# A change to a kernel

A Trainium2 kernel in raw Bass. Each change is traced through the code before it is run; then its result is given, and at the end why.

## The inputs

From the reference program:

~~~python
D_MODEL = 1024
BATCH = 1
SEQ = 512
DEPTH = 1
HEAD_DIM = 64
A_HEADS = 6
A_BRANCHES = ((128, 1), (512, 4), (2048, 16))
B_HEADS = 4
B_KEY_DIM = 32
B_VAL_DIM = 64
B_GATE_RANK = 16
B_GATE_TAU = 16.0
B_CHUNK = 16
C_HEADS = 6
C_BLOCK = 256
C_TOPK = 3
C_QCHUNK = 16
REL_BUCKETS = 32
REL_MAX_DIST = 2048
D_FF = 4 * D_MODEL
EPS = 1e-6
NEG_INF = -1e30
A_WIDTH = A_HEADS * HEAD_DIM
B_QK = B_HEADS * B_KEY_DIM
B_WIDTH = B_HEADS * B_VAL_DIM
C_WIDTH = C_HEADS * HEAD_DIM
MIX_WIDTH = A_WIDTH + B_WIDTH + C_WIDTH
IN_SIZES = (A_WIDTH, A_WIDTH, A_WIDTH, B_QK, B_QK, B_WIDTH, B_WIDTH, B_GATE_RANK, C_WIDTH, C_WIDTH, C_WIDTH)
IN_WIDTH = sum(IN_SIZES)
DEPTH_2 = 2
GRID_W = 64
CTX_LEN = 256
MLA_HEADS = 8
QK_NOPE = 64
QK_ROPE = 32
V_HEAD = 64
Q_LORA = 384
KV_LORA = 256
AXIS_ROPE = QK_ROPE // 2
ROPE_BASE = 10000.0
Q_BLOCK = 128
FNET_GROUPS = 4
FNET_GROUP_W = 64
FNET_W = FNET_GROUPS * FNET_GROUP_W
HYENA_W = 256
HYENA_CONV = 3
FILTER_EMB = 33
FILTER_ORDER = 64
OFF_Q = 0
def setup_inputs(seed=0):
    out = dict(first_inputs(seed))
    for name, value in second_inputs(seed + 1).items():
        if name != "x":
            out[name + "_2"] = value
    return out
def setup_inputs(seed=0):
    import zlib
    import numpy as np
    out = dict(_drawn_inputs(seed))
    spreads = {}
    factors = {'norm1_w': 3.53,
     'gla_b_a': 3.81,
     'gla_norm_w': 8.0,
     'norm2_w': 3.112,
     'final_norm_w': 2.7,
     'ctx_2': 4.752,
     'norm1_g_2': 3.416,
     'q_norm_g_2': 8.0,
     'kv_norm_g_2': 8.0,
     'hy_conv_b_2': 8.0,
     'hy_b1_2': 7.602,
     'hy_freq_2': 8.0,
     'hy_b2_2': 5.654,
     'norm2_g_2': 4.334}
    for name, (base, spread) in spreads.items():
        noise = np.random.default_rng([zlib.crc32(name.encode()), seed]).standard_normal(out[name].shape)
        drawn = base * np.exp(spread * noise) if base else spread * noise
        out[name] = __import__('jax').numpy.asarray(drawn.astype(out[name].dtype))
    for name, factor in factors.items():
        out[name] = (out[name] * factor).astype(out[name].dtype)
    return out
~~~

## The kernel

This version passes the check below. Parts that the changes do not touch are left out, as marked.

~~~python
import math
from contextlib import ExitStack
import numpy as np
import concourse.bass as bass
from concourse import mybir
F32 = mybir.dt.float32
F32R = mybir.dt.float32r
ALU = mybir.AluOpType
ACT = mybir.ActivationFunctionType
AX = mybir.AxisListType
P = 128
D = 1024
KT = D // P
S = 512
SC = 256
T2 = S + SC
# ... lines 17 to 26 left out
NOPE, ROPE = 64, 32
QL, KVL = 384, 256
HY = 256
SLOT = 1024
RING = 5
SPLIT_RING = 4
AHEAD = 2
GROUP = 4
# ... lines 35 to 100 left out
        lo, hi = math.log(1e-2) / 1.5, math.log(1e-2) / 0.3
# ... lines 102 to 128 left out
class Lane:
    def __init__(self, sem):
        self.sem, self.count, self.queue, self.seen = sem, 0, [], {}
    def wait(self, *after):
        for mark in marks(after):
            sem, value = mark
            if self.seen.get(id(sem), 0) < value:
                self.seen[id(sem)] = value
                self.queue.append(lambda eng, sem=sem, value=value: eng.wait_ge(sem, value))
    def issue(self, instruction, *after, signal=True):
        self.wait(*after)
        if signal:
            self.count += 1
            self.queue.append(lambda eng: instruction(eng).then_inc(self.sem, 1))
        else:
            self.queue.append(instruction)
        return (self.sem, self.count)
    def dma(self, sem, total, instruction, *after):
        self.wait(*after)
        self.queue.append(lambda eng: instruction(eng).then_inc(sem, 16))
        return (sem, total)
    def now(self):
        return (self.sem, self.count) if self.count else None
    def run(self, eng):
        for instruction in self.queue:
# ... lines 154 to 162 left out
def build(nc, dr, out_t, at, order):
    plan = at
    with ExitStack() as top:
        def sem(name):
            return top.enter_context(nc.semaphore(name))
        pe, dve, act, pool, sp = (Lane(sem(n)) for n in ("pe_step", "dve_step", "act_step", "pool_step", "sp_step"))
        lanes = [pe, dve, act, pool]
        holes = [[nc.sbuf_base + 31 & ~31, nc.sbuf_usable_end & ~31, []]]
        def sb(scope, name, shape, dtype=F32, high=False):
            size = 4 * int(np.prod(shape[1:])) + 31 & ~31
            got = next((h for h in (holes[::-1] if high else holes) if h[1] - h[0] >= size), None)
            if got is None:
                raise MemoryError(f"{name} {size}: {[(h[0], h[1] - h[0]) for h in holes]}")
            at, since = got[1] - size if high else got[0], got[2]
            got[0 if not high else 1] += -size if high else size
            if got[0] == got[1]:
                holes.remove(got)
            for lane in lanes:
                lane.wait(since)
            scope.callback(give_back, at, size)
            return nc.alloc_sbuf_tensor_at(name, shape, dtype, offset=at)
        def give_back(at, size):
# ... lines 185 to 188 left out
            while i + 1 < len(holes):
                a, b = holes[i], holes[i + 1]
                if a[1] == b[0]:
# ... lines 192 to 195 left out
                    holes[i:i + 2] = [[a[0], b[1], list(latest.values())]]
                else:
                    i += 1
        def fence():
            all_now = [lane.now() for lane in lanes]
            for lane in lanes:
                lane.wait(all_now)
# ... lines 203 to 208 stand in the diff
        MOD = sb(top, "modulation", [P, 2, 2, 48])
        GS = sb(top, "gain_scale", [P, 2, 2, 2, KT])
        gain_12 = sb(top, "gain_of_both_norms", [P, KT])
        rs = sb(top, "row_stats", [P, 12])
        psum = top.enter_context(nc.psum_tensor("psum", [P, 8, 512], F32))
        def vec(name, i=0, rows=P):
            return vecs[0:rows, VEC[name][0] + i:VEC[name][0] + i + 1]
        ring_sem = [sem(f"ring_{i}") for i in range(RING)]
# ... lines 217 to 220 left out
        split_free = [None] * SPLIT_RING
        split_mark, split_of = {}, {}
        n_split, n_split_used = [0], [0]
        def queue_loads(upto):
            while queued[0] <= upto and queued[0] < len(used if order is None else order):
# ... lines 226 to 228 left out
                name, index, width, _ = (used if order is None else order)[i]
                src = dr[name][index] if width == SLOT else dr[name][index][:, 0:width]
                landed_at[i] = dma(sp, ring_sem[i % RING], 16 * (i // RING + 1), ring[:, i % RING, 0:width], src,
                                   ring_free.get(i - RING))
                queued[0] += 1
        def load(name, index, width=SLOT, split=False):
# ... lines 235 to 242 left out
        def split_ahead(upto):
            while n_split[0] <= upto and n_split[0] < len(used if order is None else order):
                i = n_split[0]
                name, index, width, split = order[i] if order is not None else used[i]
                if split:
# ... lines 248 to 254 left out
                    hi = act.issue(lambda eng, k=k, src=src, width=width: eng.copy(WS[:, k, 0, 0:width], src),
                                   landed_at[i], split_free[k])
                    lo = v_tt(WS[:, k, 1, 0:width], src, WS[:, k, 0, 0:width].bitcast(F32), ALU.subtract, hi, split_free[k],
# ... lines 258 to 260 left out
                    n_split_used[0] += 1
                n_split[0] += 1
        def load_split(name, index, width=SLOT):
            i, _ = load(name, index, width, True)
            split_ahead(i + AHEAD if order is not None else i)
# ... lines 266 to 274 stand in the diff
                next_bank["one" if n == 2 else "pair"] = (b + n) % 8 if n == 2 else (b // 2 + 1) % 4
            return b
        def bank(b, w=512, n=1):
            if n == 1:
                return psum[:, b, 0:w]
            return psum[:, b:b + 2, :].rearrange("p b w -> p (b w)")[:, 0:w]
        def mm(out, lhsT, rhs, start, stop, *after, signal=False):
            return pe.issue(lambda eng: eng.matmul(out, lhsT, rhs, start=start, stop=stop), *after, signal=signal)
        side = [0]
        def copy(out, in_, *after):
            side[0] += 1
            if side[0] % 2:
                return act.issue(lambda eng: eng.copy(out, in_), *after)
            return dve.issue(lambda eng: eng.tensor_copy(out, in_), *after)
        def v_tt(out, a, b, op, *after, lane=None):
            return (lane or dve).issue(lambda eng: eng.tensor_tensor(out, a, b, op), *after)
        def v_ts(out, a, s1, s2, op0, op1, *after, lane=None):
            if s2 is None:
                return (lane or dve).issue(lambda eng: eng.tensor_scalar(out, a, s1, None, op0), *after)
            return (lane or dve).issue(lambda eng: eng.tensor_scalar(out, a, s1, s2, op0, op1), *after)
        def v_stt(out, a, s, b, op0, op1, *after):
            return dve.issue(lambda eng: eng.scalar_tensor_tensor(out=out, in0=a, scalar=s, in1=b, op0=op0, op1=op1), *after)
        def fn(out, in_, f, *after, **kw):
            return act.issue(lambda eng: eng.activation(out, in_, f, **kw), *after)
# ... lines 299 to 302 left out
        def neg_rowmax(out, in_, *after):
            return dve.issue(lambda eng: eng.tensor_reduce(out, in_, AX.X, ALU.max, negate=True), *after)
        def turn(out, in_, *after, signal=True):
            return pe.issue(lambda eng: eng.transpose(out, in_, C["ident"][:, :]), *after, signal=signal)
        def copy_on(lane, out, in_, *after):
            if lane is act:
                return act.issue(lambda eng: eng.copy(out, in_), *after)
            return lane.issue(lambda eng: eng.tensor_copy(out, in_), *after)
        def scan(out, decay, add, *after):
            return dve.issue(lambda eng: eng.tensor_tensor_scan(out, decay, add, 0.0, ALU.mult, ALU.add), *after)
        def dot(scratch, a, b, out, *after):
            return dve.issue(lambda eng: eng.tensor_tensor_reduce(out=scratch, in0=a, in1=b, scale=1.0, scalar=0.0,
                                                                  op0=ALU.mult, op1=ALU.add, accum_out=out), *after)
        def dma(lane, sem_, total, dst, src, *after):
            return lane.dma(sem_, total, lambda eng: eng.dma_start(dst, src), *after)
        X1, XB = [(0, S)], [(0, S), (S, T2)]
        got = {name: [sem("inputs_" + name), 0] for name in ("first", "rest", "strips", "context")}
# ... lines 320 to 326 stand in the diff
        small = {}
        for name, rows, cols in (("rel_bias", REL_BUCKETS, A_HEADS + C_HEADS), ("w_a2", B_RANK, P),
                                 ("fw1", 33, 128), ("fw2", 64, 128), ("fw3", 64, 1024)):
            small[name] = sb(top, "s_" + name, [P, cols])
            fetch(small[name][0:rows, :], dr[name])
        for n in C:
            if n not in ("ident", "ones"):
                loaded = fetch(C[n][:, :], dr["c_" + n])
        for lane in lanes:
# ... lines 336 to 349 left out
        def column_sums(sums):
            b, c = take(1), 0
            for s_ in sums:
                nt = (s_.hi - s_.lo) // P
# ... lines 354 to 360 left out
        def on_all_partitions(out, values, diagonal, *after):
            nt = values.shape[1]
# ... lines 363 to 368 left out
        def inverse_narrow(sums, n):
            b, m, nt = column_sums([sums])
# ... lines 371 to 373 left out
        def inverse_spread(nt, m):
            b = take(2)
            return b, on_all_partitions(bank(b, nt * P, 2), rs[:, 0:nt], SQ[:, 1, 0:nt * P], m, bank_free[b], bank_free[b + 1])
        def inverse(sums, n):
            return inverse_spread(*inverse_narrow(sums, n))
        def all_squares(src, nt, ranges, ready):
            sums = SquareSum(ranges)
            for t in range(nt):
                sums.add(src(t), ready[t] if isinstance(ready, list) else ready)
            return sums
        def normed(spread, src, dst, nt, ranges, gain):
            b, ready = spread
            out = []
            for t in range(nt):
                ms = []
                for r, (a, z) in enumerate(ranges):
                    ms.append(v_stt(dst(t)[:, a:z], src(t)[:, a:z], gain(t, r), bank(b + r, z - a), ALU.mult, ALU.mult, ready))
                out.append(ms)
            bank_free[b] = bank_free[b + 1] = ms
# ... lines 393 to 416 stand in the diff
            out = []
            for t in range(KT):
                m = copy_on(act, HS[:, 0, t, lo:hi], MIX[:, t, lo:hi])
                out.append(v_tt(HS[:, 1, t, lo:hi], MIX[:, t, lo:hi], HS[:, 0, t, lo:hi].bitcast(F32), ALU.subtract, m,
                                lane=pool if t % 2 else dve))
            return out
        def products(b, ranges, w_hi, w_lo, x, k, n, ready, signal):
            for w, part in ((w_hi, 0), (w_hi, 1), (w_lo, 0)):
                for r, (lo, hi) in enumerate(ranges):
                    m = mm(psum[:, b + r, 0:hi - lo], w, x(part, k, lo, hi), k == 0 and w is w_hi and part == 0,
# ... lines 427 to 445 stand in the diff
                G = sb(scope, f"hidden_{layer}", [P, 2, 2 * GROUP, width], F32R)
                act_tmp = sb(scope, f"hidden_tmp_{layer}", [P, 2, width])
                g_ready, g_read, tmp_read = {}, [None] * (2 * GROUP), [None, None]
# ... lines 449 to 467 stand in the diff
                        for i in range(2):
                            b = take(2)
                            for j in range(GROUP):
                                f = g * GROUP + j
                                k = f % (2 * GROUP)
                                w = WS[:, slot, :, (i * GROUP + j) * P:(i * GROUP + j + 1) * P]
                                last = products(b, ranges, w[:, 0, :], w[:, 1, :], lambda part, _, a, z, k=k: G[:, part, k, a:z], j, GROUP,
                                                [ready, g_ready[f]], j == GROUP - 1)
                            ms = []
                            for r, (a, z) in enumerate(ranges):
                                x, ps = X[:, m + i, a:z], psum[:, b + r, 0:z - a]
# ... lines 479 to 483 left out
                            if g == NGROUP - 1:
                                sums.add(X[:, m + i, :], ms)
                                if gained is not None:
                                    gained[0].add(X[:, m + i, :], ms, gained[1](m + i))
                        split_free[slot] = last
                        next(work, None)
                        if m % 4 == 0:
                            next(work, None)
                    for j in range(GROUP):
# ... lines 493 to 499 stand in the diff
                for _ in work:
                    pass
            return sums
# ... lines 503 to 509 stand in the diff
            items = [(u, i) for u, unit in enumerate(units) for i in range(len(unit[1]))]
            info = [dict() for _ in items]
            pt_read = [None] * NPT
            pt_done = {}
            def logits(n):
                u, i = items[n]
                head, qs, k0 = units[u]
                q0, w = qs[i]
                if heads is not None:
# ... lines 519 to 528 left out
            def exps(n):
# ... lines 530 to 532 left out
                free = info[n - NP]["pt"] if n >= NP else None
                if strip_of is not None:
                    m = v_stt(Pb[:, j, 0:w], s, scale, strip_of(d["head"], d["q0"], w), ALU.mult, ALU.add, d["logits"], free,
                              strips[0][d["head"]])
                    if items[n][1] == 3:
                        strips[1][d["head"]] = m
                        if d["head"] + 2 < 6:
                            strips[2](d["head"] + 2)
                    bank_free[d["bank"]] = m
# ... lines 542 to 550 stand in the diff
            def diag(n):
                d = info[n]
                j = n % NP
                m = recip(st[:, j, 3:4], st[:, j, 1:2], d["exp"])
                d["prob"] = fn(Pb[:, j, 0:d["w"]], Pb[:, j, 0:d["w"]], ACT.Identity, m, scale=st[:, j, 3:4])
            def turn_p(n):
                u, i = items[n]
                d = info[n]
                j = n % NP
                nk = d["w"] // P
                col = d["q0"] - units[u][1][0][0]
                last = None
                for g in range(0, nk, 4):
                    b = take(1, "turn")
                    gn = min(4, nk - g)
                    for t in range(gn):
                        last = turn(psum[:, b, t * P:(t + 1) * P], Pb[:, j, (g + t) * P:(g + t + 1) * P],
                                    d["prob"], bank_free[b] if t == 0 else None, signal=t == gn - 1)
                    m = copy(PT[:, u % NPT, g:g + gn, col:col + P], psum[:, b, 0:gn * P].rearrange("p (t q) -> p t q", q=P),
                             last, pt_read[u % NPT] if i == 0 else None)
# ... lines 571 to 578 stand in the diff
                wq = P * len(qs)
                nk = max(w for _, w in qs) // P
                r0 = 64 * (head % 2)
                for t in range(nk):
                    first = next(i for i, (_, w) in enumerate(qs) if w > t * P) * P
                    m = mm(psum[r0:r0 + DH, b, first:wq], v_of(head, k0 // P + t), PT[:, u % NPT, t, first:wq],
# ... lines 585 to 590 stand in the diff
                if 0 <= n + AHEAD_E < len(items):
                    exps(n + AHEAD_E)
                if 0 <= n + 1 < len(items):
                    diag(n + 1)
# ... lines 595 to 600 stand in the diff
        mod_cond = sem("mod_cond")
        ready_mod = {}
        cond_of = lambda v: X[:, 4 * v:4 * v + 4, S:T2]
        mod_conditions = [0]
        mod_loads = [0]
        def modulation(scope, tag, tiles_of):
            junk = sb(scope, "mod_scratch" + tag, [P, 4, D // 4])
            mod_ring = sb(scope, "mod_ring" + tag, [P, 2, 4, D // 4])
# ... lines 609 to 623 left out
            first = mod_loads[0]
            def fetch_tile(i):
# ... lines 626 to 628 left out
                return dma(pool, mod_sem[k], 16 * ((first + i) // 2 + 1), mod_ring[:, k, :, :],
                           dr["w_mod"][l, t].rearrange("p (t c) -> p t c", t=4), read[k])
            landed = {0: fetch_tile(0)}
            for i, (l, t) in enumerate(tiles_of):
# ... lines 633 to 642 left out
                for v in range(2):
                    n = 48 if l == 0 or v == 0 else 16
                    m = v_tt(MOD[:, l, v, 0:n], MOD[:, l, v, 0:n], vecs[:, b0:b0 + n], ALU.add, m)
                    for w in range(2):
                        if l == 1 and v == 1 and w == 1:
                            continue
                        n0 = VEC[f"n{w + 1}_{l}"][0]
                        sc = 24 * w + 8
                        m = v_stt(GS[:, l, w, v, :], MOD[:, l, v, sc:sc + 8], 1.0, vecs[:, n0:n0 + 8], ALU.add, ALU.mult, m)
        block1 = ExitStack()
        V = sb(block1, "values", [P, S // P, D])
        B_ = sb(block1, "gla_in", [P, 5, S])
        qk = [ExitStack(), ExitStack()]
# ... lines 656 to 662 stand in the diff
            def f(ps, a, z, mark):
                m = copy(dst, ps, mark)
                proj.append(m)
                return m
            return f
        NH = A_HEADS + C_HEADS
        ROWS = nc.dram_tensor("bias_scratch", [NH, STRIP], F32, kind="Internal").ap()
        STRIPS = nc.dram_tensor("strip_scratch", [NH, P, S], F32, kind="Internal").ap()
        strip_saved = [None, None]
        def make_strips(scope):
            s_rows = sem("bias_rows_saved")
            s_raw = [sem("strip_raw_0"), sem("strip_raw_1")]
            s_saved = [sem("strip_saved_0"), sem("strip_saved_1")]
# ... lines 676 to 702 left out
            for h in range(NH):
# ... lines 704 to 707 left out
                b = take(1)
                flipped[k] = mm(bank(b), flip[:, :], raw[:, k, :], True, True, loaded_raw[h], bank_free[b], signal=True)
                m = copy(out[:, k, :], bank(b), flipped[k], strip_saved[k])
                bank_free[b] = m
                strip_saved[k] = dma(pool, s_saved[k], 16 * (h // 2 + 1), STRIPS[h], out[:, k, :], m)
        dsts = [QK[0][:, i, :] for i in range(6)] + [B_[:, i, :] for i in range(4)] + [QK[1][:, i, :] for i in range(6)]
        beside = ExitStack()
        strips_made = make_strips(beside)
# ... lines 716 to 728 stand in the diff
                slot, ready = load_split("w_v1", (half, s))
                for j in range(2):
                    k = 2 * s + j
                    for part, w in ((0, 0), (1, 0), (0, 1)):
                        for t in range(4):
                            m = mm(bank(bs[t]), HS[:, part, k, t * P:(t + 1) * P], WS[:, slot, w, j * 512:(j + 1) * 512],
                                   k == 0 and part + w == 0, k == KT - 1 and w == 1, ready,
                                   bank_free[bs[t]] if k == 0 and part + w == 0 else None, signal=(j == 1 and t == 3 and w == 1))
                split_free[slot] = m
# ... lines 738 to 744 left out
        for _ in strips_made:
            pass
        for _ in modulated:
            pass
        for lane in lanes:
# ... lines 750 to 755 left out
        s_strip = [sem("strip_load_0"), sem("strip_load_1")]
# ... lines 757 to 830 left out
        with ExitStack() as scope:
# ... lines 832 to 883 left out
            work = states()
            p_read, e_read, acc_done = [None, None], [None, None], [None, None]
            ready = {}
# ... lines 887 to 921 left out
            for pr in range(2):
                sq, inv = E_[:, pr, :], D1[:, pr, :]
# ... lines 924 to 928 left out
                m = v_ts(inv, bank(b), EPS, None, ALU.add, None, m, pool.now())
                bank_free[b] = m
                m = fn(inv, inv, ACT.Sqrt, m)
                m = recip(inv, inv, m)
                m = v_stt(inv, inv, vec("gla_norm", pr), ACC[:, pr, :], ALU.mult, ALU.mult, m)
                gla[f"out_{pr}"] = v_tt(H[:, 3 + pr, 0:S], (la, e1)[pr][:, :], inv, ALU.mult, gate_r[pr], m)
        front.close()
        block1.close()
        with ExitStack() as tail:
# ... lines 938 to 949 stand in the diff
            squares_2 = sb(tail, "squares_with_gain", [P, 2, S])
            sums_gained = SquareSum(X1, squares_2)
            context_sums = []
            def beside_mlp(scope):
                yield from modulation(scope, "_b", [(0, t) for t in range(MOD_FIRST, 48)] + [(1, t) for t in range(48)])
                act.wait(dve.now())
                landed = fetch(X[:, :, S:T2], dr["ctx_t"], "context")
                for _ in range(3):
                    yield
                context_sums.append(SquareSum([(S, T2)]))
                for t in range(KT):
# ... lines 961 to 967 stand in the diff
            m1 = inverse_root(rs[:, 0:4], m1)
            m2 = v_tt(rs[:, 4:8], psum[:, b, 4:8], rs[:, 0:4], ALU.mult, m1)
            m2 = v_tt(rs[:, 4:8], rs[:, 4:8], rs[:, 0:4], ALU.mult, m2)
            m2 = v_ts(rs[:, 4:8], rs[:, 4:8], 1.0 / D, EPS, ALU.mult, ALU.add, m2)
            m = v_ts(rs[:, 8:10], psum[:, b, 8:10], 1.0 / D, EPS, ALU.mult, ALU.add, m)
            bank_free[b] = m
            m = inverse_root(rs[:, 4:10], [m, m2])
            m = v_tt(rs[:, 4:8], rs[:, 4:8], rs[:, 0:4], ALU.mult, m)
            b = take(2)
# ... lines 977 to 982 left out
        filter_sem = [sem("filter_saved_0"), sem("filter_saved_1")]
        filter_saves = [0]
        s_filter = sem("filter_load")
        filter_loads = [0]
        def make_filters(scope, l, streams, norms):
# ... lines 988 to 992 left out
            for si, (lo, hi, nm) in enumerate(streams):
                L = hi - lo
                nt = L // P
# ... lines 996 to 1008 left out
                slot, landed = load("tables", plan["emb_" + nm][0], L)
# ... lines 1010 to 1021 left out
                for t0 in range(0, nt, 2):
                    slot, landed = load("tables", plan["decay_" + nm][0] + t0 // 2)
                    for t in (t0, t0 + 1):
# ... lines 1025 to 1034 left out
                        saved[j] = dma(pool, filter_sem[j], 16 * ((filter_saves[0] + 1) // 2), FILTERS[l][nm][:, t], both[:, j], u1, u2)
# ... lines 1036 to 1052 left out
        for l in range(2):
            last_layer = l == 1
            RG = X1 if last_layer else XB
# ... lines 1056 to 1058 left out
            LAT = sb(layer, f"latents_{l}", [P, 5, T2])
            KR = sb(layer, f"k_rope_{l}", [P, T2])
            norms = sb(layer, f"filter_norms_{l}", [P, 2, 2])
            tmp = SQ
# ... lines 1063 to 1066 left out
            HS = sb(norm_in, f"normed_in_{l}", [P, 2, KT, T2], F32R)
            filters_made = {}
            gain = (lambda t, r: gain_12[:, t:t + 1] if r == 0 else GS[:, 0, 0, 1, t:t + 1]) if l == 0 else (
                lambda t, r: GS[:, 1, 0, r, t:t + 1])
            spread = (both_spread[0], [both_spread[1], final_ready, gain_both]) if l == 0 else inverse(sums, D)
            h_ready = normed_split(spread, HS, XB, gain, lambda t, r: MOD[:, l, r, t:t + 1])
            proj = []
            def keep2(dst):
                def f(ps, a, z, mark):
                    m = copy(dst[:, a:z], ps, mark)
                    proj.append(m)
                    return m
# ... lines 1079 to 1084 left out
            def kr_out(ps, a, z, mark):
                if a == 0:
                    m, m1 = rotated(KR[64:96, a:z], ps, a, [mark, h_ready])
                    proj.append(m)
                    return m
                m = copy(KR[64:96, a:z], ps[64:96], mark)
                proj.append(m)
                return m
            x_of = lambda part, k, a, z: HS[:, part, k, a:z]
            beside = ExitStack()
            filters = make_filters(beside, l, streams, norms)
            next(filters)
# ... lines 1097 to 1104 stand in the diff
                    bank_free[final_bank] = m
                else:
                    next(filters, None)
            for _ in filters:
                pass
            for lane in lanes:
                lane.wait(proj, list(filters_made.values()))
# ... lines 1112 to 1114 left out
            H = sb(mix2, f"mix_2_{l}", [P, KT, T2], high=True)
# ... lines 1116 to 1118 left out
            def short_conv(i):
                m = fn(U[:, i, 0:hi_all], HU[:, i, 0:hi_all], ACT.Identity, bias=vecs[:, cb + i:cb + i + 1],
                       scale=vecs[:, cw + 6 + i:cw + 7 + i])
# ... lines 1122 to 1129 left out
                z_ready[i] = v_tt(Z(i)[:, 0:hi_all], Z(i)[:, 0:hi_all], U[:, 4 + i, 0:hi_all], ALU.mult, m)
            lat_q = lambda t: LAT[:, t, :]
            lat_kv = lambda t: LAT[:, 3 + t, :]
            narrow = [None]
            made_norm = {}
# ... lines 1135 to 1141 stand in the diff
                made_norm["kv"] = normed(inverse_spread(*narrow[0]), lat_kv, lat_kv, 2, XB, lambda t, r: vec(f"kvn_{l}", t))
            def to_narrow(n):
                def f():
                    narrow[0] = inverse_narrow(narrow[0], n)
                return f
            conv = lambda i: lambda: short_conv(i)
            z_of = lambda i: lambda: make_z(i)
            with ExitStack() as scope:
                A_ = sb(scope, f"fourier_mid_{l}", [P, T2 // P, 512])
# ... lines 1151 to 1158 left out
                def over_tokens(lo, hi, nm, works):
                    b = take(2)
                    i0, n_rows, wid = plan["fourier_" + nm]
                    L = hi - lo
                    nt = L // P
                    for t in range(nt):
                        slot, landed = load("tables", i0 + t, wid)
# ... lines 1166 to 1194 left out
            def make_values(ts):
                slot, landed = load("w_uv", l)
# ... lines 1197 to 1204 left out
            with ExitStack() as one:
# ... lines 1206 to 1257 left out
                def back(si, lo, hi, nm, y_done):
                    L = hi - lo
# ... lines 1260 to 1283 left out
                else:
# ... lines 1285 to 1287 left out
                    y_done, _ = multiply_spectra(*streams[1])
# ... lines 1289 to 1291 left out
            with ExitStack() as scope:
# ... lines 1293 to 1295 left out
                def make_pair(p):
# ... lines 1297 to 1299 left out
                    slot, landed = load("w_uq", (l, p), 2 * 3 * P)
                    for h in heads:
                        free = logits_done.get(h - 3)
# ... lines 1303 to 1317 left out
                    slot, landed = load("w_uk", (l, p), 2 * P)
# ... lines 1319 to 1332 left out
                units = []
                for h in range(MH):
                    units.append((h, [(P * i, T2) for i in range(4)], 0))
                    if not last_layer:
                        units.append((h, [(S + P * i, SC) for i in range(2)], S))
                making = [iter(())]
                def feed(h, first):
                    if first and h % 2 == 0:
                        for _ in making[0]:
                            pass
# ... lines 1343 to 1349 stand in the diff
                          heads=(feed, made, logits_done))
            layer.close()
            def gate(comp):
                return lambda m, a: MOD[:, l, 0 if a == 0 else 1, comp * 8 + m:comp * 8 + m + 1]
            with ExitStack() as tail:
                HS = sb(tail, f"mix_split_2_{l}", [P, 2, KT, T2], F32R)
# ... lines 1356 to 1373 stand in the diff
        for t in range(KT):
            m = dma(sp, stored, 16 * (t + 1), out_t[:, t, :], X[:, t, 0:S], done[t])
        sp.wait(m)
        if order is None:
            return used
        with nc.Block() as block:
            @block.tensor
            def _(eng):
                pe.run(eng)
            @block.vector
            def _(eng):
                dve.run(eng)
            @block.scalar
            def _(eng):
                act.run(eng)
            @block.gpsimd
            def _(eng):
                pool.run(eng)
            @block.sync
            def _(eng):
# ... lines 1394 to 1396 left out
def lay_out(a):
# ... lines 1398 to 1403 left out
    AQ, AK, AV, BQ, BK, BV, BR, BA, CQ, CK, CV, _ = np.cumsum([0, 384, 384, 384, 128, 128, 256, 256, 16, 384, 384, 384])
# ... lines 1405 to 1407 left out
    d["w_in1"] = np.stack([tiles(w, slice(s, s + P)) for s in starts] + [slots_of(ba)])
    wv = np.concatenate([w[:, AV:AV + 384], w[:, BV:BV + 256], w[:, CV:CV + 384]], 1)
    d["w_v1"] = np.ascontiguousarray(wv.reshape(4, 2, P, 2, 512).transpose(3, 0, 2, 1, 4).reshape(2, 4, P, 1024))
    d["w_out1"] = np.stack([tiles(a["w_out"][0], c) for c in cols(KT)])
    def ff2(w):
        return np.ascontiguousarray(w.reshape(NGROUP, GROUP, P, KT // 2, 2, P).transpose(0, 3, 2, 4, 1, 5).reshape(NGROUP, KT // 2, P, SLOT))
    d["w_ff1"] = np.stack([tiles(a["w_ff1"][0], c) for c in cols(FT)])
# ... lines 1415 to 1419 left out
    st = [P * i for i in range(5)] + [off_f + P * i for i in range(8)]
    pad = np.zeros((D, 64), np.float32)
    kr = [slots_of(np.concatenate([pad, w2[l][:, off_kr + j], w2[l][:, off_kr + swap]], 1)) for l in range(2)]
    d["w_in2"] = np.stack([np.stack([tiles(w2[l], slice(s, s + P)) for s in st] + [kr[l]]) for l in range(2)])
# ... lines 1424 to 1432 left out
    d["w_out2"] = np.stack([np.stack([tiles(a["w_out_2"][l], c) for c in cols(KT)]) for l in range(2)])
    d["w_mlp1"] = np.stack([np.stack([tiles(a["w_mlp1_2"][l], c) for c in cols(FT)]) for l in range(2)])
# ... lines 1435 to 1460 left out
def kernel(**inputs):
# ... lines 1462 to 1464 left out
    def blank():
        nc = bacc.Bacc("TRN2", target_bir_lowering=False, num_devices=1)
        dr = {n: nc.dram_tensor("in_" + n, a.shape, F32, kind="ExternalInput").ap() for n, a in arrays.items()}
        return nc, dr, nc.dram_tensor("out_t", (P, KT, S), F32, kind="ExternalOutput").ap()
    order = build(*blank(), at, None)
    nc, dr, out_t = blank()
# ... lines 1471 to 1474 left out
~~~

## The check

Each version is built for the chip and then run in the instruction-level simulator with its race detector on. The run must end, and the outputs must be finite and agree with the reference within bounds. A version can fail by a data race, a semaphore race, a deadlock, NaN or inf, wrong values, a read of memory that it has not written, or a refusal by the build. The simulator fills memory that was never written with NaN and refuses most reads of bytes that still belong to an earlier tile.

## Change 1, to the kernel above

~~~diff
--- before.py
+++ after.py
@@ -203,6 +203,7 @@
         ring = sb(top, "weight_ring", [P, RING, SLOT])
         WS = sb(top, "weight_split", [P, SPLIT_RING, 2, SLOT], F32R)
         SQ = sb(top, "squares", [P, 2, T2])
+        SQF = sb(top, "shifted", [P, T2])
         X = sb(top, "residual", [P, KT, T2])
         C = {n: sb(top, "c_" + n, [P, CONST_W[n]]) for n in CONSTS if n not in ("bucket_of", "log_reach", "flip")}
         vecs = sb(top, "vecs", [P, VECS])
@@ -266,9 +267,9 @@
             return split_of[i], split_mark[i]
         bank_free = [None] * 8
         next_bank = {"pair": 0, "one": 0, "turn": 0}
-        PAIRS, ONES, TURN = [0, 2, 4, 6], [0, 1, 2, 3, 4, 5, 6, 7], [6, 7]
+        PAIRS, ONES, TURN = [0, 2, 4, 6], [0, 1, 2, 3, 4, 5, 6, 7], [4, 5, 6, 7]
         def take(n=1, pool_=None):
-            kind, banks = (pool_, {"turn": TURN, "logits": [0, 2, 4], "row": [0, 1, 2, 3, 4, 5]}[pool_]) if pool_ else ("pair", PAIRS) if n == 2 else ("one", ONES)
+            kind, banks = (pool_, {"turn": TURN, "logits": [0, 2], "row": [0, 1, 2, 3]}[pool_]) if pool_ else ("pair", PAIRS) if n == 2 else ("one", ONES)
             b = banks[next_bank.get(kind, 0) % len(banks)]
             next_bank[kind] = next_bank.get(kind, 0) + 1
             if pool_ is None:
@@ -320,7 +321,8 @@
         def fetch(dst, src, group="rest"):
             got[group][1] += 16
             return dma(act, got[group][0], got[group][1], dst, src)
-        fetch(X[:, :, 0:S], dr["x_t"], "first")
+        x_sem = [sem(f"x_{i}") for i in range(4)]
+        x_landed = [dma(sp, x_sem[i], 16, X[:, 2 * i:2 * i + 2, 0:S], dr["x_t"][:, 2 * i:2 * i + 2, :]) for i in range(4)]
         for n in ("ident", "ones"):
             fetch(C[n][:, :], dr["c_" + n], "first")
         first_loaded = fetch(vecs[:, :], dr["vecs"], "first")
@@ -393,24 +395,37 @@
             return out
         def normed_split(spread, HS, ranges, gain, shift=None):
             b, ready = spread
-            out = []
+            out, tmp_made, split = [], {}, {}
             last = [None, None]
+            full = SQF[:, :]
+            full_read = None
+            def scaled(t):
+                tmp_made[t] = [v_stt(SQ[:, t % 2, a:z], X[:, t, a:z], gain(t, r), bank(b + r, z - a), ALU.mult, ALU.mult, ready, last[t % 2])
+                               for r, (a, z) in enumerate(ranges)]
+            scaled(0)
             for t in range(KT):
-                ms, tm = [], []
+                if t + 1 < KT:
+                    scaled(t + 1)
+                ms = []
                 for r, (a, z) in enumerate(ranges):
-                    m = v_stt(SQ[:, t % 2, a:z], X[:, t, a:z], gain(t, r), bank(b + r, z - a), ALU.mult, ALU.mult, ready, last[t % 2])
-                    tm.append(m)
+                    m = tmp_made[t][r]
                     tmp, hi, lo = SQ[:, t % 2, a:z], HS[:, 0, t, a:z], HS[:, 1, t, a:z]
                     if shift is None:
-                        m = act.issue(lambda eng, hi=hi, tmp=tmp: eng.copy(hi, tmp), m)
-                        m = v_tt(lo, tmp, hi.bitcast(F32), ALU.subtract, m, lane=pool)
+                        m = copy_on(act, hi, tmp, m)
+                        m = v_tt(lo, tmp, hi.bitcast(F32), ALU.subtract, m, lane=pool if t % 2 else dve)
+                    elif t % 2:
+                        h = fn(hi, tmp, ACT.Identity, m, bias=shift(t, r), scale=1.0)
+                        m = fn(full[:, a:z], tmp, ACT.Identity, m, full_read, bias=shift(t, r), scale=1.0)
+                        m = v_tt(lo, full[:, a:z], hi.bitcast(F32), ALU.subtract, m, h, lane=pool)
                     else:
                         m = fn(hi, tmp, ACT.Identity, m, bias=shift(t, r), scale=1.0)
                         m = v_stt(lo, tmp, shift(t, r), hi.bitcast(F32), ALU.add, ALU.subtract, m)
                     ms.append(m)
                 last[t % 2] = ms
+                if t % 2:
+                    full_read = ms
                 out.append(ms)
-            bank_free[b] = bank_free[b + 1] = tm
+            bank_free[b] = bank_free[b + 1] = tmp_made[KT - 1]
             return out
         def split_mix(HS, MIX, ranges):
             lo, hi = ranges[0][0], ranges[-1][1]
@@ -427,19 +442,17 @@
                            k == n - 1 and w is w_lo, ready, bank_free[b + r] if k == 0 and w is w_hi and part == 0 else None,
                            signal=signal and w is w_lo and r == len(ranges) - 1)
             return m
-        def product(chunks, x, x_ready, ranges, take_out):
-            b = take(2)
-            total = sum(c[2] for c in chunks)
-            k = 0
-            for name, index, nk in chunks:
-                slot, ready = load_split(name, index, nk * P)
-                for j in range(nk):
-                    last = products(b, ranges, WS[:, slot, 0, j * P:(j + 1) * P], WS[:, slot, 1, j * P:(j + 1) * P], x, k, total,
-                                    [ready, x_ready[k] if isinstance(x_ready, list) else x_ready], j == nk - 1)
-                    k += 1
-                split_free[slot] = last
-            for r, (lo, hi) in enumerate(ranges):
-                bank_free[b + r] = take_out(psum[:, b + r, 0:hi - lo], lo, hi, last)
+        def product(weights, x, x_ready, ranges, take_outs):
+            bs = [take(2) for _ in weights]
+            slots = [load_split(*w) for w in weights]
+            for k in range(KT):
+                for i, (b, (slot, ready)) in enumerate(zip(bs, slots)):
+                    last = products(b, ranges, WS[:, slot, 0, k * P:(k + 1) * P], WS[:, slot, 1, k * P:(k + 1) * P], x, k, KT,
+                                    [ready, x_ready[k] if isinstance(x_ready, list) else x_ready], k == KT - 1)
+                    if k == KT - 1:
+                        split_free[slot] = last
+                        for r, (lo, hi) in enumerate(ranges):
+                            bank_free[b + r] = take_outs[i](psum[:, b + r, 0:hi - lo], lo, hi, last)
         def mlp(layer, w1, w2, HS, ranges, x_ready, gate, work, gained=None):
             with ExitStack() as scope:
                 width = ranges[-1][1]
@@ -449,19 +462,22 @@
                 sums = SquareSum(ranges)
                 x_of = lambda part, k, a, z: HS[:, part, k, a:z]
                 lo, hi = ranges[0][0], ranges[-1][1]
-                def up(f):
-                    k, j = f % (2 * GROUP), f % 2
-                    ms = []
-                    def relu(ps, a, z, mark):
-                        r = act_tmp[:, j, a:z]
-                        got_it = fn(r, ps, ACT.Relu, mark, tmp_read[j])
-                        h = fn(G[:, 0, k, a:z], r, ACT.Square, got_it, g_read[k])
-                        sq = v_tt(r, r, r, ALU.mult, h, lane=pool)
-                        ms.append(v_tt(G[:, 1, k, a:z], r, G[:, 0, k, a:z].bitcast(F32), ALU.subtract, sq, g_read[k]))
-                        return got_it
-                    product([w1(f)], x_of, x_ready, ranges, relu)
-                    g_ready[f] = tmp_read[j] = ms
-                    next(work, None)
+                def up(*fs):
+                    def relu_of(f):
+                        k, j = f % (2 * GROUP), f % 2
+                        before, ms = tmp_read[j], []
+                        g_ready[f] = tmp_read[j] = ms
+                        def relu(ps, a, z, mark):
+                            r = act_tmp[:, j, a:z]
+                            got_it = fn(r, ps, ACT.Relu, mark, before)
+                            h = fn(G[:, 0, k, a:z], r, ACT.Square, got_it, g_read[k])
+                            sq = v_tt(r, r, r, ALU.mult, h, lane=pool)
+                            ms.append(v_tt(G[:, 1, k, a:z], r, G[:, 0, k, a:z].bitcast(F32), ALU.subtract, sq, g_read[k]))
+                            return got_it
+                        return relu
+                    product([w1(f) for f in fs], x_of, x_ready, ranges, [relu_of(f) for f in fs])
+                    for _ in fs:
+                        next(work, None)
                 def down(g):
                     for m in range(0, KT, 2):
                         slot, ready = load_split(*w2(g, m // 2))
@@ -493,7 +509,9 @@
                         g_read[(g * GROUP + j) % (2 * GROUP)] = last
                 for g in range(NGROUP + 1):
                     if g < NGROUP:
-                        for j in range(GROUP):
+                        if g == 0:
+                            up(0, 1)
+                        for j in range(2 if g == 0 else 0, GROUP):
                             up(g * GROUP + j)
                     if g > 0:
                         down(g - 1)
@@ -503,7 +521,7 @@
         def attention(scope, tag, units, scale, q_of, k_of, v_of, strip_of, put, kmax, work=iter(()), strips=None, heads=None):
             one = kmax <= 512
             AHEAD_L, AHEAD_E = (5, 3) if one else (3, 2)
-            NP, NPT = AHEAD_E + 1, 1 if one else 2
+            NP, NPT = AHEAD_E + 1, 2
             Pb = sb(scope, tag + "_prob", [P, NP, kmax])
             PT = sb(scope, tag + "_probT", [P, NPT, kmax // P, S])
             st = sb(scope, tag + "_stat", [P, NP, 4])
@@ -542,9 +560,8 @@
                     m = neg_rowmax(st[:, j, 0:1], Pb[:, j, 0:w], m)
                     m = fn(Pb[:, j, 0:w], Pb[:, j, 0:w], ACT.Exp, m, bias=st[:, j, 0:1], scale=1.0, accum_out=st[:, j, 1:2])
                 else:
-                    m = neg_rowmax(st[:, j, 2:3], s, d["logits"], free)
-                    m = v_ts(st[:, j, 0:1], st[:, j, 2:3], scale, None, ALU.mult, None, m)
-                    m = fn(Pb[:, j, 0:w], s, ACT.Exp, m, free, bias=st[:, j, 0:1], scale=scale, accum_out=st[:, j, 1:2])
+                    m = neg_rowmax(st[:, j, 0:1], s, d["logits"], free)
+                    m = fn(Pb[:, j, 0:w], s, ACT.Exp, m, free, bias=st[:, j, 0:1], scale=1.0, accum_out=st[:, j, 1:2])
                     for r in range(d["nb"]):
                         bank_free[d["bank"] + r] = m
                 d["exp"] = m
@@ -571,8 +588,11 @@
                     bank_free[b] = m
                     pt_done.setdefault(u, []).append(m)
                 d["pt"] = last
+                if waiting[0] is not None:
+                    values(waiting[0])
+                    waiting[0] = None
                 if i == len(units[u][1]) - 1:
-                    values(u)
+                    waiting[0] = u
             def values(u):
                 head, qs, k0 = units[u]
                 b = take(1, "turn")
@@ -585,6 +605,7 @@
                            t == 0, t == nk - 1, pt_done[u], bank_free[b] if t == 0 else None, signal=t == nk - 1)
                 pt_read[u % NPT] = m
                 bank_free[b] = put(head, psum[r0:r0 + DH, b, 0:wq], qs[0][0], qs[0][0] + wq, m)
+            waiting = [None]
             for n in range(-AHEAD_L, len(items)):
                 if 0 <= n + AHEAD_L < len(items):
                     logits(n + AHEAD_L)
@@ -595,6 +616,7 @@
                 if n >= 0:
                     turn_p(n)
                 next(work, None)
+            values(waiting[0])
             for _ in work:
                 pass
         mod_sem = [sem("mod_ring_0"), sem("mod_ring_1")]
@@ -656,7 +678,7 @@
         QK = [sb(qk[1 - g], f"q_and_k_{1 - g}", [P, 6, S]) for g in range(2)][::-1]
         HS_1 = ExitStack()
         HS = sb(HS_1, "normed_1", [P, 2, KT, S], F32R)
-        h_ready = normed_split(inverse(all_squares(lambda t: X[:, t, :], KT, X1, None), D), HS, X1, lambda t, r: vec("norm1", t))
+        h_ready = normed_split(inverse(all_squares(lambda t: X[:, t, :], KT, X1, [x_landed[t // 2] for t in range(KT)]), D), HS, X1, lambda t, r: vec("norm1", t))
         x_of = lambda part, k, a, z: HS[:, part, k, a:z]
         proj = []
         def keep(dst):
@@ -716,13 +738,15 @@
         modulated = modulation(beside, "_a", [(0, t) for t in range(MOD_FIRST)])
         next(strips_made)
         next(modulated)
-        for i, dst in enumerate(dsts):
-            product([("w_in1", i, KT)], x_of, h_ready, X1, keep(dst))
-            next(strips_made, None)
+        dsts.append(B_[:, 4, :])
+        product([("w_in1", 0), ("w_in1", 1)], x_of, h_ready, X1, [keep(dsts[0]), keep(dsts[1])])
+        for i in range(2, len(dsts)):
+            product([("w_in1", i)], x_of, h_ready, X1, [keep(dsts[i])])
             next(modulated, None)
+            if i > 2:
+                next(strips_made, None)
             if i > 3:
                 next(modulated, None)
-        product([("w_in1", 16, KT)], x_of, h_ready, X1, keep(B_[:, 4, :]))
         for half in range(2):
             bs = [take(1) for _ in range(4)]
             for s in range(4):
@@ -938,12 +962,15 @@
             HS = sb(tail, "mix_split_1", [P, 2, KT, S], F32R)
             ready = split_mix(HS, H, X1)
             sums = SquareSum(X1)
-            for m_ in range(KT):
-                def add_x(ps, a, z, mark, m_=m_):
+            def add_x(m_):
+                def f(ps, a, z, mark):
                     done = v_tt(X[:, m_, a:z], ps, X[:, m_, a:z], ALU.add, mark)
                     sums.add(X[:, m_, :], done)
                     return done
-                product([("w_out1", m_, KT)], lambda part, k, a, z: HS[:, part, k, a:z], ready, X1, add_x)
+                return f
+            x_of = lambda part, k, a, z: HS[:, part, k, a:z]
+            for ms in [(0, 1)] + [(i,) for i in range(2, KT)]:
+                product([("w_out1", i) for i in ms], x_of, ready, X1, [add_x(i) for i in ms])
             fence()
             mix1.close()
             h_ready = normed_split(inverse(sums, D), HS, X1, lambda t, r: vec("norm2", t))
@@ -961,7 +988,7 @@
                     context_sums[0].add(X[:, t, :], landed)
                     yield
             with ExitStack() as scope:
-                sums = mlp("1", lambda f: ("w_ff1", f, KT), lambda g, m: ("w_ff2", (g, m)), HS, X1, h_ready, None,
+                sums = mlp("1", lambda f: ("w_ff1", f), lambda g, m: ("w_ff2", (g, m)), HS, X1, h_ready, None,
                            beside_mlp(scope), (sums_gained, lambda t: vec("final1", t)))
             b, m, _ = column_sums([sums, sums_gained, context_sums[0]])
             m1 = v_ts(rs[:, 0:4], psum[:, b, 0:4], 1.0 / D, EPS, ALU.mult, ALU.add, m)
@@ -1097,8 +1124,10 @@
             tiles_in = [(i, RG, keep2(LAT[:, i, :])) for i in range(3)] + [(i, XB, keep2(LAT[:, i, :])) for i in range(3, 5)]
             tiles_in += [(13, XB, kr_out)] + [(7 + i, RG, keep2(HU[:, i, :])) for i in range(6)]
             tiles_in += [(5 + i, RG, keep2(FU[:, i, :])) for i in range(2)]
-            for n, (i, rg, out) in enumerate(tiles_in):
-                product([("w_in2", (l, i), KT)], x_of, h_ready, rg, out)
+            together = tiles_in[:2]
+            product([("w_in2", (l, i)) for i, _, _ in together], x_of, h_ready, RG, [out for _, _, out in together])
+            for n, (i, rg, out) in enumerate(tiles_in[2:]):
+                product([("w_in2", (l, i))], x_of, h_ready, rg, [out])
                 if l == 0 and n < 2:
                     for t in range(4 * n, 4 * n + 4):
                         m = v_stt(X[:, t, 0:S], X[:, t, 0:S], vec("final1", t), bank(final_bank), ALU.mult, ALU.mult, final_ready)
@@ -1135,7 +1164,9 @@
             def q_squares():
                 narrow[0] = all_squares(lat_q, 3, RG, None)
             def q_norm():
-                made_norm["q"] = normed(inverse_spread(*narrow[0]), lat_q, lat_q, 3, RG, lambda t, r: vec(f"qn_{l}", t))
+                nt, m = narrow[0]
+                m = v_ts(rs[:, 0:nt], rs[:, 0:nt], 1.0 / math.sqrt(NOPE + ROPE), None, ALU.mult, None, m)
+                made_norm["q"] = normed(inverse_spread(nt, m), lat_q, lat_q, 3, RG, lambda t, r: vec(f"qn_{l}", t))
             def kv_squares():
                 narrow[0] = all_squares(lat_kv, 2, XB, None)
             def kv_norm():
@@ -1343,7 +1374,7 @@
                     if first and h % 2 and h + 1 < MH:
                         making[0] = make_pair((h + 1) // 2)
                     next(making[0], None)
-                attention(scope, f"mla{l}", units, 1.0 / math.sqrt(NOPE + ROPE),
+                attention(scope, f"mla{l}", units, None,
                           lambda h, a, z: QH[0:96, h % 3, a:z], lambda h, a, z: KH[0:96, h % 3, a:z],
                           lambda h, t: VH[:, t, h * DH:(h + 1) * DH], None,
                           lambda h, ps, a, z, mark: copy(H[64 * (h % 2):64 * (h % 2) + 64, h // 2, a:z], ps, mark), T2,
@@ -1356,18 +1387,20 @@
                 ready = split_mix(HS, H, RG)
                 sums = SquareSum(RG)
                 x_of = lambda part, k, a, z: HS[:, part, k, a:z]
-                for m_ in range(KT):
+                def add_x(m_):
                     ms = []
-                    def add_x(ps, a, z, mark, m_=m_, ms=ms):
+                    def f(ps, a, z, mark):
                         ms.append(v_stt(X[:, m_, a:z], ps, gate(2)(m_, a), X[:, m_, a:z], ALU.mult, ALU.add, mark))
                         if z == RG[-1][1]:
                             sums.add(X[:, m_, :], ms)
                         return ms[-1]
-                    product([("w_out2", (l, m_), KT)], x_of, ready, RG, add_x)
+                    return f
+                for ms in [(0, 1)] + [(i,) for i in range(2, KT)]:
+                    product([("w_out2", (l, i)) for i in ms], x_of, ready, RG, [add_x(i) for i in ms])
                 fence()
                 mix2.close()
                 h_ready = normed_split(inverse(sums, D), HS, RG, lambda t, r: GS[:, l, 1, r, t:t + 1], lambda t, r: MOD[:, l, r, 24 + t:25 + t])
-                sums = mlp(f"2_{l}", lambda f: ("w_mlp1", (l, f), KT), lambda g, m: ("w_mlp2", (l, g, m)), HS, RG, h_ready, gate(5), iter(()))
+                sums = mlp(f"2_{l}", lambda f: ("w_mlp1", (l, f)), lambda g, m: ("w_mlp2", (l, g, m)), HS, RG, h_ready, gate(5), iter(()))
             fence()
         done = normed(inverse(sums, D), lambda t: X[:, t, :], lambda t: X[:, t, :], KT, X1, lambda t, r: vec("final2", t))
         stored = sem("stored")
~~~

### Trace

1. Hunks in order.
 - `SQF`, `[P, T2]`: 3072 bytes per partition, added in `top`.
 - Pools: `TURN` becomes banks 4 to 7, "logits" pairs 0 and 2, "row" banks 0 to 3.
 - X load: four DMAs on `sp`, semaphores `x_0` to `x_3`, two tiles each.
 - `normed_split`: scaling runs one tile ahead. Odd shifted tiles go through `SQF` and the pool engine.
 - `product`: several weights at once, k outermost, one `take(2)` and one split slot per weight.
 - `mlp`: `up(0, 1)` together.
 - `attention`: `NPT` always 2, `values` deferred one item, the scale leaves the unstripped branch.
 - Block 1: inputs 0 and 1 together, `B_[:, 4, :]` appended to `dsts`, fewer strip steps between products.
 - `w_out1` and `w_out2`: tiles 0 and 1 together.
 - `w_in2`: `tiles_in[:2]` together, then the loop over `tiles_in[2:]` with its `n < 2` block.
 - `q_norm`: `rs` multiplied by 1/sqrt(96).

2. Space. `SQF` adds 3072 bytes, and `PT` in a 512-wide attention goes from 8192 to 16384 bytes. The block 1 attention allocations are left out, so no total can be formed. This stays a residual risk.

3. Logits pools: can a bank be retaken before its reader is emitted? At trip n of the 768-wide attention, `logits(n + 3)` comes before `exps(n + 2)`. With two pairs, item n+3 takes the pair of item n+1, whose `exps` came at trip n-1 and set `bank_free`. In the 512-wide case `logits(n + 5)` takes the bank of n+1 out of four, and `exps` has reached n+2. Both are covered if the left-out `logits` lines use these pools. The bank requests of `make_pair` and `states` are left out too.

4. X load. `x_landed[t // 2]` goes to each square: t=0,1 wait on `x_0`, t=6,7 on `x_3`, each for 16, one DMA per semaphore. The DMA notes give a full 16 as "landed". `scaled` reads X after `ready`, which follows the column sums of all eight squares. The "first" group counts itself through `got`, so its total shrinks with it. Closed.

5. `normed_split`, SQ slots. `scaled(1)` is emitted before tile 0 is split, and writes `SQ[:, 1]`; `ready` covers the earlier PE read of that slot's diagonal. At t=3 `scaled(4)` writes `SQ[:, 0]` and waits `last[0]`, set at t=2. At t=7 nothing is scaled. For odd shifted tiles the pool subtraction waits both ACT results, so `ms` covers both reads of `tmp`; the next odd tile's write of `full` waits `full_read`. The pool operands all lie in SBUF. Across calls `full_read` restarts at None, but the new `ready` depends on products that consumed every old `lo`. Closed.

6. `product`, split slots. For weights i and i+1, the second `load_split` splits up to i+3 on the replay build. Slots i to i+3 fill the four. The slot of i+3 belonged to i-1, whose `split_free` the previous product set. Interleaved groups sit in separate banks, so no `start` clears another group's bits. Slots are fine.

7. `up`. `before` is captured before `tmp_read[j] = ms`. For f=0,1 j is 0 and 1, and f=2 gets the filled list of f=0. Group 0 covers 0, 1, then 2, 3. Later groups cover j 0 to 3. Correct.

8. Deferred `values`. `turn_p` of unit u+1, item 0, copies into `PT[(u + 1) % 2]`. That slot's reader `values(u - 1)` was emitted after item 0 of unit u. Later copies wait on a later PE mark, and matmuls complete in program order as the Trainium skill's TensorE page states. `waiting` exists before the loop, and the last unit is flushed. `rs` scaling waits `m`, the spread takes the new `m`, and the path from latent through `w_uq` and rotation is linear, so the softmax argument is unchanged. The strip branch still uses `scale`. Closed.

9. Block 1 projection. `dsts` has 6+4+6 = 16 entries, plus one makes 17; i=16 reaches `B_[:, 4, :]` with `("w_in1", 16)`. The strip generator gets 14 steps inside the loop and is drained afterwards. Covered.

10. `w_in2` at l=0: which banks are held across products? `bank(final_bank)` is read by
 `m = v_stt(X[:, t, 0:S], ..., bank(final_bank), ..., final_ready)`
 for t 0 to 3 at n=0 and t 4 to 7 at n=1, and `bank_free[final_bank] = m` follows only then. Until that line, `bank_free[final_bank]` is an older mark, which cannot cover reads not yet emitted.

11. Count `take(2)` calls before that release. Before the change: product n=0, then product n=1, so two takes and two of the four pairs. After it: the joint product takes two pairs, loop trip n=0 takes a third, trip n=1 takes a fourth, and only then is the bank released. Inside the loop `filters` advances only in the `else` branch, so nothing takes a bank in between. `next_bank["pair"]` steps by one through `[0, 2, 4, 6]`, so four consecutive takes cover all four pairs whatever the start.

12. Does each product write both banks of its pair? At l=0 `RG = XB`, so ranges (0,512) and (512,768) write `psum[:, b, 0:512]` and `psum[:, b + 1, 0:256]`. All eight banks are written by the end of the fourth product, `final_bank` among them, and the DVE reads all 512 columns of it for t 4 to 7 after that product in program order. Those reads wait `final_ready` alone.

13. Which product hits it? The assignment of `final_bank` is in left-out lines after `b = take(2)`. If it is the newest bank taken, the cycle returns to it on the fourth take. Then the fourth product's first matmul waits only the stale `bank_free`, the weight split (emitted about two products earlier) and `h_ready`. None of those marks follows the DVE reads for t 0 to 3, emitted just before. PE writes and DVE reads the same bank unordered, which the PSUM page lists as a collision as well. If the hit comes on an earlier take, the product's DVE copy may order the read after the overwrite, and the result is wrong numbers instead.

14. The remaining joint products, `w_out1`, `w_out2` and `up(0, 1)`, hold no spread bank in the printed lines. `normed_split` releases its own bank at its end.

15. Weighing. Space (H) is possible but unsupported by any sum. The overwrite of `final_bank` before its last readers is certain from the printed take order. Its likeliest first form is an unordered PE write against the DVE reads of that bank; wrong values are the second form. The forecast is a data race in PSUM at the second layer group's first projections.

Verdict before the run: it fails with a data race (chance of passing: 7 in 100).

### Result

The version failed with a data race.

~~~text
PsumBankConflict: PSUM bank conflict (core 0): Activation READ(psum) and the earlier DVE READ(psum) both use PSUM bank 6, partitions 0-31, and nothing orders them: the earlier instruction is DVE instruction #934 and engine Activation is only synchronized with DVE instructions through #929.
Prior Instruction I-13288 : DVE TensorScalarPtr out=[dt.float32@residual_53_set+5376:[[6144, 128], [1, 512]]] in=[dt.float32@residual_53_set+5376:[[6144, 128], [1, 512]], dt.float32@vecs_62_set+23:[[231, 128], [1, 1]], dt.float32@psum_set+3072:[[4096, 128], [1, 512]]] op0=AluOpType.mult reverse0=False op1=AluOpType.mult reverse1=False apply_transpose=False is_tensor_scalar_addr=False is_scalar_tensor_tensor=True is_tensor_tensor_scan=False negate_second_output=False  update:S[dve_step]++1
Current Instruction I-16446 : ACT TensorCopy wait:S[pe_step]>=318 out=[dt.float32@latents_0_115_set+2304:[[3840, 128], [1, 512]]] in=[dt.float32@psum_set+3072:[[4096, 128], [1, 512]]]  update:S[act_step]++1
  F
~~~

## Trying a fix

Steps 11 and 12 found it: bank 6 is `final_bank`, DVE #934 is its t=7 read (5376 = 7 × 768), ACT copies latent 3 (2304 = 3 × 768). Steps 10 and 13 misplace the release: trip n=0 already sets it. All eight reads must precede it and the fourth take.

~~~diff
--- before.py
+++ after.py
@@ -1129,6 +1129,6 @@
             for n, (i, rg, out) in enumerate(tiles_in[2:]):
                 product([("w_in2", (l, i))], x_of, h_ready, rg, [out])
-                if l == 0 and n < 2:
-                    for t in range(4 * n, 4 * n + 4):
+                if l == 0 and n == 0:
+                    for t in range(KT):
                         m = v_stt(X[:, t, 0:S], X[:, t, 0:S], vec("final1", t), bank(final_bank), ALU.mult, ALU.mult, final_ready)
                     bank_free[final_bank] = m
~~~

All eight reads of `final_bank` now stand after the third take, and `bank_free[final_bank]` carries the mark of t=7, so the fourth product's first matmul waits for them. Trip n=1 no longer replaces the mark of its own copy. The new risk is that `filters` advances one product earlier; its takes and loads are partly left out. The 768-wide attention, with fewer logits banks and deferred `values`, has yet to run. Both risks look small. Chance of passing: 82 in 100.

The patched version passed the check.

The run confirms the repair of bank 6: with all eight reads and their mark emitted before the fourth take, the check passes; the patched version was not run on a chip. The patch cures the fault, since PE now waits for t 7. It gives up the spreading of the final-norm reads over two trips, and at `l == 0` `filters` advances inside the loop from one trip earlier. The joint products stay; no run tested the other hunks alone.

## Why change 1 failed

The deciding rule is the message's: two engines on the same partitions of one PSUM bank need an order. The Trainium skill's PSUM page agrees, by bank and 32-partition quadrant, read against read included. The old loop's two takes before the last final-norm reads protected the bank. A chip would be harmed (not run): collision error 1004 is possible, and t 4 to 7 would scale X by projection data whatever the timing. `copy` alternates engines, so with the first range of latent 3 on ACT its second range is on DVE; that copy waits for the product's last matmul and stands before t 4 to 7 in the DVE queue.

The trace in hindsight. Steps 10 to 12 decided it, and the recount agrees on the takes. Steps 10 and 11 are false in saying that the bank is released only after t 4 to 7: `bank_free[final_bank] = m` stands inside the `if`, after the `for`, so it also runs at n = 0 and records the mark of t = 3.

Step 15 is false in "likeliest first form is an unordered PE write against the DVE reads": the reported pair is an ACT read against the DVE read of t = 7.

Step 13 rested on left-out lines for `final_bank`; the message confirms the hit on the fourth take. Its PE race against t 0 to 3 is false: the mark recorded at n = 0 is in `bank_free[6]` when the fourth product is emitted, so PE waits for those reads. That leaves only t 4 to 7 unprotected. It gave wrong numbers only as the alternative for an earlier take; here both faults occur together.

The space doubt of step 2 closes: the failing version and the patched version both built.

To carry over. When a change adds or moves takes from a rotating PSUM pool, count the takes between a long-held bank's allocation and the emission of its last reader. When the rotation returns to that bank, its next writer must be ordered after the last reader on every engine that reads it; here that means recording the last reader's mark before that take. An earlier reader's mark does not cover it.
